# A change to a kernel

A Trainium2 kernel in raw Bass. Each change is traced through the code before it is run; then its result is given, and at the end why.

## The inputs

From the reference program:

~~~python
D_MODEL = 1024
BATCH = 1
SEQ = 512
DEPTH = 2
N_A_LAYERS = DEPTH // 2
N_B_LAYERS = DEPTH - N_A_LAYERS
EPS = 1e-6
CHUNK = 128
A_WIDTH = 2 * D_MODEL
A_GROUP_WIDTH = 256
A_GROUPS = A_WIDTH // A_GROUP_WIDTH
HEAD_DIM = 128
DILATED_GROUPS = ((128, 1), (512, 4), (2048, 16))
N_GROUPS = len(DILATED_GROUPS)
Q_HEADS_PER_GROUP = D_MODEL // HEAD_DIM
KV_HEADS_PER_GROUP = 2
Q_PER_KV = Q_HEADS_PER_GROUP // KV_HEADS_PER_GROUP
N_Q_HEADS = N_GROUPS * Q_HEADS_PER_GROUP
N_KV_HEADS = N_GROUPS * KV_HEADS_PER_GROUP
B_WIDTH = Q_HEADS_PER_GROUP * HEAD_DIM
BAND = 128
DEPTH_2 = 1
HEAD_DIM_2 = 64
FOX_HEADS = 8
DIFF_HEADS = 4
FOX_WIDTH = FOX_HEADS * HEAD_DIM_2
DIFF_WIDTH = DIFF_HEADS * 2 * HEAD_DIM_2
MIX_WIDTH = FOX_WIDTH + DIFF_WIDTH
IN_WIDTH = 3 * FOX_WIDTH + FOX_HEADS + 3 * DIFF_WIDTH
D_FF = ((8 * D_MODEL // 3 + 255) // 256) * 256
BLOCK_Q = 128
_drawn_inputs = setup_inputs
def setup_inputs(seed=0):
    out = dict(first_inputs(seed))
    for name, value in second_inputs(seed + 1).items():
        if name != "x":
            out[name + "_2"] = value
    return out
def setup_inputs(seed=0):
    import zlib
    import numpy as np
    out = dict(_drawn_inputs(seed))
    spreads = {}
    factors = {'a_ada_b': 8.0,
     'a_norm_g': 4.894,
     'a_sgu_g': 8.0,
     'a_b_spatial': 8.0,
     'kv_ada_b': 8.0,
     'kv_norm_g': 8.0,
     'k_norm_g': 8.0,
     'b_ada_b': 8.0,
     'b_norm_g': 8.0,
     'b_q_norm_g': 8.0,
     'ln1_g_2': 42.424,
     'ln2_g_2': 42.761,
     'b_f_2': 192.487,
     'fox_qk_g_2': 59.235,
     'diff_qk_g_2': 64.0,
     'diff_lam_2': 3.196,
     'diff_norm_g_2': 200.0}
    for name, (base, spread) in spreads.items():
        noise = np.random.default_rng([zlib.crc32(name.encode()), seed]).standard_normal(out[name].shape)
        drawn = base * np.exp(spread * noise) if base else spread * noise
        out[name] = __import__('jax').numpy.asarray(drawn.astype(out[name].dtype))
    for name, factor in factors.items():
        out[name] = (out[name] * factor).astype(out[name].dtype)
    return out
~~~

## The kernel

This version passes the check below. Parts that the changes do not touch are left out, as marked.

~~~python
import math
import numpy as np
import concourse.bass as bass
from concourse import mybir
from concourse.alu_op_type import AluOpType as ALU
F32 = mybir.dt.float32
F32R = mybir.dt.float32r
ACT = mybir.ActivationFunctionType
AX = mybir.AxisListType.X
P = 128
TOK = 512
TB = TOK // P
# ... lines 13 to 23 left out
FF1, FF2 = 16, 6
# ... lines 25 to 37 left out
W_DN2 = W_GU2 + FF2
W_END = W_DN2 + 4
# ... lines 40 to 78 left out
def program(nc, d):
# ... lines 80 to 90 left out
    KB = 1024
# ... lines 92 to 95 left out
    w_raw = [at(f"w_raw{s}", [P, 2048], take(8 * KB)) for s in range(2)]
# ... lines 97 to 109 left out
    w_hi = [at(f"w_hi{s}", [P, 2048], off_whi[s], F32R) for s in range(2)]
    w_lo = [at(f"w_lo{s}", [P, 2048], off_wlo[s], F32R) for s in range(2)]
# ... lines 112 to 228 left out
    def sem(name):
        return nc.alloc_semaphore(name)
# ... lines 231 to 233 left out
    w_loaded = [sem("w_loaded0"), sem("w_loaded1")]
# ... lines 235 to 242 left out
    hi_done, lo_done, lo_half_done = sem("hi_done"), sem("lo_done"), sem("lo_half_done")
    mm_done, acc_freed, v_gelu_done = sem("mm_done"), sem("acc_freed"), sem("v_gelu_done")
    gains_ready, ws_ready = sem("gains_ready"), sem("ws_ready")
    lam_part, lam_exp, lam_ready = sem("lam_part"), sem("lam_exp"), sem("lam_ready")
    sq_ready, sq_added, qsq_ready = sem("sq_ready"), sem("sq_added"), sem("qsq_ready")
    qlo_ready, half_zeroed, half_ready = sem("qlo_ready"), sem("half_zeroed"), sem("half_ready")
    sum_done, ln_done, y0_done, half_done = sem("sum_done"), sem("ln_done"), sem("y0_done"), sem("half_done")
    newton_done, rstd_done = sem("newton_done"), sem("rstd_done")
    gs_done, hx_done, hhi_done, hlo_done = sem("gs_done"), sem("hx_done"), sem("hhi_done"), sem("hlo_done")
    hx_start = sem("hx_start")
    xghi_done, xglo_done, shift_ready = sem("xghi_done"), sem("xglo_done"), sem("shift_ready")
    bias_done, bias_ready, pre_normed = sem("bias_done"), sem("bias_ready"), sem("pre_normed")
    v_sums_done, v_stat_dve, v_stat_act = sem("v_sums_done"), sem("v_stat_dve"), sem("v_stat_act")
    v_staged, mix_done, mix_freed = sem("v_staged"), sem("mix_done"), sem("mix_freed")
    gelu_done, tanh_done, uz_done = sem("gelu_done"), sem("tanh_done"), sem("uz_done")
    y_done, yhi_done, ylo_done = sem("y_done"), sem("yhi_done"), sem("ylo_done")
    qk_done, s_freed, max_done, exp_done = sem("qk_done"), sem("s_freed"), sem("max_done"), sem("exp_done")
    apart_done, spread_done, joint_step, far_ready, far_exp = sem("apart_done"), sem("spread_done"), sem("joint_step"), sem("far_ready"), sem("far_exp")
    p_ready, turn_done, v_placed = sem("p_ready"), sem("turn_done"), sem("v_placed")
    pt_act, pv_done = sem("pt_act"), sem("pv_done")
    z_exp, z_freed, z_part = sem("z_exp"), sem("z_freed"), sem("z_part")
    head_out, ybhi_done, yblo_done = sem("head_out"), sem("ybhi_done"), sem("yblo_done")
    wf_zeroed, wfhi_done, wflo_done, fg_done = sem("wf_zeroed"), sem("wfhi_done"), sem("wflo_done"), sem("fg_done")
    fgate_act, fgate_dve, c_masked_done, dist_scaled = sem("fgate_act"), sem("fgate_dve"), sem("c_masked_done"), sem("dist_scaled")
    cum_stored, c_row_loaded = sem("cum_stored"), sem("c_row_loaded")
# ... lines 268 to 273 stand in the diff
    def norm2(t, mi):
        return N_2 + 4 * t + max(0, t - 1) + mi
    def norm_d(a):
        return N_2 + (8, 13, 18, 19)[a]
    UNITS2 = [(kind, qb) for qb in range(TB) for kind in (2, 0, 1)]
    def ge(eng, semaphore, value):
        if not isinstance(value, int) or value > 0:
            eng.wait_ge(semaphore, value)
    V_CHUNKS = (*range(2, 8), *range(W_KV + 1, W_B, 2), *(W_Q2 + 3 * t + 2 for t in range(4)))
    def weights_at(u, par):
        if isinstance(u, int) and 2 * u + par in V_CHUNKS:
            return wv_hi[par], wv_lo[par]
        return w_hi[par], w_lo[par]
    def next_chunk(u, par):
        return (u, 1) if par == 0 else (u + 1, 0)
    def dilated(tile):
        return tile.rearrange("p (i r) -> p r i", r=4)
    def four(tile):
        return tile.rearrange("p (r i) -> p r i", r=4)
    def natural(tile, b):
        return four(tile)[:, :, 32 * b:32 * b + 32]
    TURNS = [[(0, P), (1, 0), (1, P), (2, 0)], [(2, P), (3, 0), (3, P)]]
    TURNS += [[(c, lo) for c in pair for lo in (2 * P, 3 * P)] for pair in ((0, 1), (2, 3))]
    def s_reads(u):
        before = sum(2 if kind == 2 else 1 for kind, qb in UNITS2[:u])
        return before, before % 2
    block = nc.Block()
    with block:
        @block.sync
        def _(sp):
            weights, ada_weights = d["weights"], d["ada"]
            def load(u, par, used=2048):
                src = weights[bass.ds(2 * u + par, 1), :, 0:used].rearrange("a p n -> p (a n)")
                sp.lower_ap_dma(src)
                ge(sp, lo_done, 2 * u + par - 3)
                sp.dma_start(w_raw[par][:, 0:used], src).then_inc(w_loaded[par], 16)
            def ada_row(k):
                src = ada_weights[bass.ds(k, 1), :, :].rearrange("a p n -> p (a n)")
                sp.lower_ap_dma(src)
                return src
            def ada_v_loads(u, par):
                for e in range(UNITS_V):
                    k = 2 * UNITS_V * u + UNITS_V * par + e
                    src = ada_row(k)
                    if isinstance(u, int) and k < UNITS_V:
                        sp.wait_ge(up_done, 12)
                    else:
                        sp.wait_ge(ada_done, k - 3)
                    sp.dma_start(ada_v[e][:, :], src).then_inc(ada_v_loaded[e], 16)
            def ada_loads(u, par):
                for e in range(UNITS_UZ):
                    k = 2 * UNITS_UZ * u + UNITS_UZ * par + e + FIRST_UZ_UNIT
                    src = ada_row(k)
                    if not (isinstance(u, int) and k < FIRST_UZ_UNIT + 2):
                        sp.wait_ge(ada_done, k - 1)
                    sp.dma_start(ada_raw[e][:, :], src).then_inc(ada_loaded[e], 16)
            def ada_out_loads(u, par):
                for e in range(UNITS_OUT):
                    k = 2 * UNITS_OUT * u + UNITS_OUT * par + e + FIRST_OUT_UNIT
                    src = ada_row(k)
                    if isinstance(u, int) and par == 0:
                        sp.wait_ge(ada_done, FIRST_OUT_UNIT - 1 + min(e, 1))
                        if e == 2:
                            sp.wait_ge(mix_done, AT)
                    else:
                        sp.wait_ge(ada_done, k - 3)
                    sp.dma_start(ada_out[e][:, :], src).then_inc(ada_out_loaded[e], 16)
            def ada_up_load(kt):
                if kt >= UP:
                    sp.wait_ge(up_done, 2 * (kt - UP) + 2)
                sp.dma_start(ada_up[kt % UP][:, :, :].rearrange("p e k -> p (e k)"), d["ada_first"][kt]).then_inc(ada_up_loaded[kt % UP], 16)
            sp.dma_start(c_in[:, :], d["c"]).then_inc(c_loaded, 16)
            for half in range(2):
                sp.dma_start(x[:, 4 * half:4 * half + 4, :], d["x"][:, 4 * half:4 * half + 4, :]).then_inc(x_loaded[half], 16)
            sp.dma_start(vecs[:, :], d["vecs"]).then_inc(vecs_loaded, 16)
            def first_load(half):
                for par in range(2):
                    part = slice(1024 * half, 1024 * half + 1024)
                    sp.dma_start(w_first[par][:, 4 * half:4 * half + 4, :].rearrange("p k n -> p (k n)"), weights[par][:, part])\
# ... lines 353 to 360 left out
            for par in range(2):
                load(1, par)
            ada_v_loads(0, 0)
            sp.dma_start(csil[1][:, :], d["c_2"][0].partition_broadcast(P)).then_inc(c2_loaded, 16)
            sp.dma_start(consts[:, :], d["tiles"]).then_inc(consts_loaded, 16)
            sp.dma_start(ws_t[:, :, :], d["spatial"]).then_inc(ws_loaded, 16)
            sp.dma_start(lam_rows[:, :], d["diff_lam_2"][0].rearrange("a b -> (a b)").partition_broadcast(P)).then_inc(small_loaded, 16)
            sp.dma_start(bf_col[:, :], d["b_f_2"].rearrange("a h -> h a")).then_inc(small_loaded, 16)
            sp.dma_start(wf_raw[:, :, :], d["forget"]).then_inc(small_loaded, 16)
            sp.dma_start(b_sp[:, :, :], d["a_b_spatial"][0].rearrange("g t -> (g t)").partition_broadcast(P)
                         .rearrange("p (g t) -> p g t", g=GROUPS)).then_inc(small_loaded, 16)
            load(2, 0)
            ada_v_loads(0, 1)
            load(2, 1)
            ada_v_loads(1, 0)
            ada_v_loads(1, 1)
            with sp.Fori(3, W_UZ // 2 + 1) as u:
                for par in range(2):
                    load(u, par)
                    ada_v_loads(u - 1, par)
            for par in range(2):
                load(W_UZ // 2 + 1, par)
                ada_loads(0, par)
            with sp.Fori(W_UZ // 2 + 2, W_OUTA // 2 + 1) as u:
                for par in range(2):
                    load(u, par)
                    ada_loads(u - W_UZ // 2 - 1, par)
            for par in range(2):
                load(W_OUTA // 2 + 1, par)
                ada_out_loads(0, par)
            with sp.Fori(W_OUTA // 2 + 2, W_KV // 2 + 1) as u:
                for par in range(2):
                    load(u, par)
                    ada_out_loads(u - W_OUTA // 2 - 1, par)
            for w in range(W_KV + 2, W_KV + 6):
                load(*divmod(w, 2))
            sp.wait_ge(acc_freed, 2 * W_KV - 12)
            for r in range(4):
                for b in range(4):
                    sp.dma_start(v_b[32 * r:32 * r + 32, b, 0:256], v_turn[32 * b:32 * b + 32, r, :]).then_inc(v_placed, 16)
            with sp.Fori(W_KV // 2 + 3, W_Q2 // 2) as u:
                for par in range(2):
                    load(u, par)
            with sp.Fori(W_Q2 // 2, W_DN2 // 2) as u:
# ... lines 405 to 410 stand in the diff
                sp.dma_start(d["out"][:, m, :], x[:, m, :]).then_inc(stored, 16)
            sp.wait_ge(stored, 16 * KT)
        @block.gpsimd
        def _(pool):
            def stage(j, par):
                ge(pool, mix_done, j - 1)
                nc.gpsimd.tensor_tensor(v_stage[par][:, :, :], v[:, :, bass.ds(j * P, P)],
                                        v_stat[:, 5, :].unsqueeze(2).broadcast_to([P, TB, P]), ALU.mult).then_inc(v_staged, 1)
            def sum_squares(k, total, tile):
                for m in range(1, KT - 1):
                    pool.wait_ge(sq_ready, 8 * k + m + 1)
                    if m > 1:
                        pool.wait_ge(sq_added, 6 * k + m - 1)
                    nc.gpsimd.tensor_tensor(total, tile(0) if m == 1 else total, tile(m), ALU.add).then_inc(sq_added, 1)
            nc.gpsimd.memset(one_row[:, :], 1.0).then_inc(one_ready, 1)
            nc.gpsimd.memset(idle[:, :].bitcast(F32), 0.0).then_inc(idle_ready, 1)
            nc.gpsimd.memset(half_r[:, :].bitcast(F32), 0.0).then_inc(half_zeroed, 1)
            nc.gpsimd.memset(eps_tile[:, :], EPS)
            nc.gpsimd.memset(ones_r[:, :].bitcast(F32), 1.0).then_inc(ones_ready, 1)
            pool.wait_ge(half_zeroed, 1)
            pool.wait_ge(ones_ready, 1)
            for e in range(2):
                if e:
                    pool.wait_ge(half_ready, 1)
                part = slice(64 * e, 64 * e + 64)
                nc.gpsimd.memset(half_r[part, part].bitcast(F32), 1.0).then_inc(half_ready, 1)
            pool.wait_ge(half_ready, 2)
            pool.wait_ge(v_stat_dve, 3)
            stage(0, 0)
            stage(1, 1)
            with pool.Fori(1, AT // 2) as i:
                for par in range(2):
                    stage(2 * i + par, par)
            sum_squares(1, sq_sum[:, :], lambda m: sq_a[m % 2][:, :])
            def quarters(m):
                pool.wait_ge(exp_done, 4 * m + 4)
                ge(pool, spread_done, m)
                stats = row_stat[:, 0, :, :].rearrange("p k n -> p (k n)").unsqueeze(1).broadcast_to([P, 4, 16])
                nc.gpsimd.tensor_tensor(row_apart[:, :, :], stats, own_quarter.unsqueeze(2).broadcast_to([P, 4, 16]), ALU.mult).then_inc(apart_done, 1)
            pool.wait_ge(blocks_loaded, 16)
            for m in range(QH):
                quarters(m)
            pool.wait_ge(pv_done, 4 * QH)
            nc.gpsimd.memset(wf_hi[:, :, :].bitcast(F32), 0.0).then_inc(wf_zeroed, 1)
# ... lines 455 to 460 stand in the diff
            def to_hi(u, par, used=2048):
                act.wait_ge(w_loaded[par], 16 * u)
                if not (isinstance(u, int) and 2 * u + par == 2):
                    act.wait_ge(mm_done, 4 * u + 2 * par - 2)
                nc.scalar.activation(weights_at(u, par)[0][:, 0:used], w_raw[par][:, 0:used], ACT.Copy).then_inc(hi_done, 1)
            def rstd_start(k, total, count, whole=False):
                act.wait_ge(sum_done, k + 1)
                ge(act, rstd_done if whole else newton_done, k)
                nc.scalar.activation(y0[:, :], total, ACT.Ln, scale=1.0 / count, bias=eps_col).then_inc(ln_done, 1)
                act.wait_ge(ln_done, k + 1)
                nc.scalar.activation(y0[:, :], y0[:, :], ACT.Exp, scale=-0.5).then_inc(y0_done, 1)
                act.wait_ge(y0_done, k + 1)
                if not whole:
                    act.wait_ge(rstd_done, k)
                nc.scalar.activation(y0_half[:, :], y0[:, :], ACT.Square, scale=math.sqrt(0.5 / count)).then_inc(half_done, 1)
            def square(src, hi, full, bias=0.0):
                nc.scalar.activation(hi[:, :], src[:, :], ACT.Square, bias=bias)
                nc.scalar.activation(full[:, :], src[:, :], ACT.Square, bias=bias).then_inc(qsq_ready, 1)
            def h_round(e, shift, dilate, kts=range(KT), h=h_hi):
                for kt in kts:
                    act.wait_ge(hx_done, 8 * e + kt + 1)
                    src, dst = hx[kt % 2][:, :], h[:, kt, :]
                    nc.scalar.activation(four(dst) if dilate else dst, dilated(src) if dilate else src, ACT.Identity,
                                         bias=mods[:, shift + kt:shift + kt + 1]).then_inc(hhi_done, 1)
            def x_round(i, m, dilate=False):
                act.wait_ge(gs_done, (1, 3, 4)[i])
                if dilate:
                    nc.scalar.activation(four(h_hi[:, m, :]), dilated(x[:, m, :]), ACT.Identity, scale=gscale[:, m:m + 1]).then_inc(xghi_done, 1)
                else:
                    nc.scalar.activation(xg_hi[:, m, :], x[:, m, :], ACT.Identity, scale=gscale[:, m:m + 1]).then_inc(xghi_done, 1)
# ... lines 491 to 503 left out
            for kt in range(KT):
                if kt == KT - 1:
                    to_hi(1, 0)
# ... lines 507 to 509 left out
                nc.scalar.activation(h_full[:, kt, :], x_n[:, kt, :], ACT.Identity, bias=shift, scale=gain).then_inc(hx_done, 1)
                act.wait_ge(hx_done, kt + 1)
                nc.scalar.activation(h_hi[:, kt, :], h_full[:, kt, :], ACT.Copy).then_inc(hhi_done, 1)
# ... lines 513 to 531 left out
            to_hi(1, 1)
# ... lines 533 to 535 left out
            to_hi(2, 0)
            v_chunk(1, 0)
            v_chunk(1, 1)
            for u in range(2, W_UZ // 2):
                for par in range(2):
                    to_hi(*next_chunk(u, par))
# ... lines 542 to 544 left out
            nc.scalar.activation(v_stat[:, 1, :], v_stat[:, 0, :], ACT.Ln, scale=1.0 / AW, bias=eps_col).then_inc(v_stat_act, 1)
            act.wait_ge(v_stat_act, 1)
            nc.scalar.activation(v_stat[:, 2, :], v_stat[:, 1, :], ACT.Exp, scale=-0.5).then_inc(v_stat_act, 1)
            act.wait_ge(v_stat_act, 2)
            nc.scalar.activation(v_stat[:, 3, :], v_stat[:, 2, :], ACT.Square, scale=math.sqrt(0.5 / AW)).then_inc(v_stat_act, 1)
            act.wait_ge(lam_part, 2)
            nc.scalar.activation(lam_two[:, :], lam_two[:, :], ACT.Exp).then_inc(lam_exp, 1)
            def uz_pair(u):
                j = 2 * u - W_UZ
                for par in range(2):
                    to_hi(*next_chunk(u, par))
# ... lines 556 to 560 left out
                    nc.scalar.activation(tanh_z[:, :], G[2 * par + 1][:, :], ACT.Tanh, scale=0.5).then_inc(tanh_done, 1)
                    act.wait_ge(y_done, j + par + 1)
                    nc.scalar.activation(y_hi[:, j + par, :], mixed[par][:, :], ACT.Copy).then_inc(yhi_done, 1)
# ... lines 564 to 569 left out
            for m in range(KT):
                to_hi(*divmod(W_OUTA + m + 1, 2))
                if m == KT - 1:
                    to_hi(W_KV // 2, 1)
# ... lines 574 to 577 left out
            to_hi(W_KV // 2 + 1, 0)
# ... lines 579 to 582 left out
            to_hi(W_KV // 2 + 1, 1)
            rstd_start(N_K, NB[:, :], P, True)
            rstd_start(N_K + 1, NB[:, :], P)
            for c in range(1, NKV // 2):
                u = W_KV // 2 + c
                for par in range(2):
                    tiles = (4 * c + 2 * par - 4, 4 * c + 2 * par - 3)
                    if (c, par) != (1, 0):
                        to_hi(*next_chunk(u, par))
# ... lines 592 to 602 left out
            def head(n, p, mho, attend, project):
# ... lines 604 to 607 left out
                def z_start():
                    act.wait_ge(mm_done, 2 * w0)
                    act.wait_ge(acc_freed, 2 * w0 - 17)
                    nc.scalar.activation(z_t[:, :], G[1][:, :], ACT.Exp, scale=-1.0).then_inc(z_exp, 1)
                    if not (isinstance(n, int) and n < 3):
                        act.wait_ge(head_out, n - 2)
                    nc.scalar.activation(z_b[1 - p][:, :], G[1][:, :], ACT.Copy).then_inc(z_freed, 1)
# ... lines 615 to 624 left out
                def turn_copy(m, c):
# ... lines 626 to 628 left out
                    nc.scalar.activation(p_t[c % 2][:, 0:width], (T0, T1)[c % 2][:, 0:width], ACT.Copy).then_inc(pt_act, 1)
# ... lines 630 to 640 left out
                if project:
                    to_hi(u0, 1)
                else:
                    to_hi(*divmod(W_OUTB + 1, 2))
# ... lines 645 to 654 left out
                if project:
                    squares(1)
                    rstd_start(k + 1, NB[:, :], P)
                    to_hi(u0 + 1, 0)
# ... lines 659 to 664 left out
            def out_round(n, p, mho):
                act.wait_ge(head_out, n - 1)
                nc.scalar.activation(yb_hi[:, mho + 4 * p, :], yb[:, :], ACT.Copy).then_inc(ybhi_done, 1)
# ... lines 668 to 676 left out
            for c in range(4):
                if c < 3:
                    to_hi(*divmod(W_OUTB + c + 2, 2))
                else:
                    act.wait_ge(wf_zeroed, 2)
                    act.wait_ge(small_loaded, 64)
                    nc.scalar.activation(wf_hi[:, :, 0:8], wf_raw[:, :, :], ACT.Copy).then_inc(wfhi_done, 1)
                for m in (2 * c, 2 * c + 1):
                    if m == KT - 1:
                        to_hi(*divmod(W_Q2 + 1, 2))
# ... lines 687 to 701 left out
            nc.scalar.activation(gate_exp[:, :], gate_abs[:, :], ACT.Exp, scale=-1.0).then_inc(fgate_act, 1)
            to_hi(*divmod(W_Q2 + 2, 2))
# ... lines 704 to 709 left out
            def turn2_copy(n):
                act.wait_ge(turn2_done, n + 1)
                width = (UNITS2[n % 12][1] + 1) * P
                nc.scalar.activation(pt_2[n % 3][:, 0:width], T0[:, 0:width], ACT.Copy).then_inc(pt2_done, 1)
            def fox_round(a):
                act.wait_ge(pv2_done, 12 * a + 12)
                nc.scalar.activation(m_hi[:, a, :], AD[:, :], ACT.Copy).then_inc(mhi_done, 1)
# ... lines 717 to 721 left out
            def diff_round(a):
                act.wait_ge(rstd_done, norm_d(a) + 1)
                nc.scalar.activation(m_hi[:, 4 + a, :], d_out[:, :], ACT.Copy).then_inc(mhi_done, 1)
# ... lines 725 to 734 left out
            to_hi(*divmod(W_Q2 + 3, 2))
# ... lines 736 to 738 left out
            for t in range(1, 5):
# ... lines 740 to 742 left out
                for u in range(12):
# ... lines 744 to 746 left out
                    if project and u == 8:
                        to_hi(*divmod(w0 + 3, 2))
# ... lines 749 to 752 left out
                    for e in range(sets):
                        ex = nc.scalar.activation(s_2[n % 3][:, e, 0:width], s_2[n % 3][:, e, 0:width], ACT.Exp, scale=-1.0,
# ... lines 755 to 762 left out
                    if t == 4 and u == 5:
                        to_hi(*divmod(W_OUT2 + 1, 2))
                    if project and u == 1:
                        to_hi(*divmod(w0 + 1, 2))
# ... lines 767 to 775 left out
                    if project and u == 4:
                        to_hi(*divmod(w0 + 2, 2))
# ... lines 778 to 783 left out
            for c in range(4):
                if c < 3:
                    to_hi(*divmod(W_OUT2 + c + 2, 2))
                for m in (2 * c, 2 * c + 1):
                    if m == KT - 1:
                        to_hi(W_GU1 // 2, 1)
# ... lines 790 to 793 left out
            to_hi(W_GU1 // 2 + 1, 0)
            def gate_up(u, f, par, first):
                shifted = isinstance(u, int) and par == 0
                if shifted:
                    act.wait_ge(pre_normed, 4)
                    nc.scalar.activation(tanh_g[0][:, :], pre[0][:, :], ACT.Tanh).then_inc(tanhg_done, 1)
                else:
                    if not isinstance(u, int):
                        to_hi(*next_chunk(u, par))
                    act.wait_ge(mm_done, 4 * u + 2 * par + 1)
                    ge(act, gulo_done, f + first - 1)
                    nc.scalar.activation(tanh_g[par][:, :], G[2 * par][:, :], ACT.Tanh, scale=0.5).then_inc(tanhg_done, 1)
                if shifted:
                    act.wait_ge(pre_normed, 6)
                else:
                    act.wait_ge(acc_freed, 4 * u + 2 * par - 14)
                nc.scalar.activation(gu_hi[:, f, :], gu[par][:, :], ACT.Copy).then_inc(guhi_done, 1)
            for par in range(2):
                gate_up(W_GU1 // 2, par, par, 0)
            with act.Fori(W_GU1 // 2 + 1, W_DN1 // 2) as u:
                for par in range(2):
                    gate_up(u, 2 * (u - W_GU1 // 2) + par, par, 0)
            with act.Fori(W_DN1 // 2, W_GU2 // 2) as u:
                for par in range(2):
                    to_hi(*next_chunk(u, par))
# ... lines 819 to 826 stand in the diff
                return tile.bitcast(F32)
            def stt(out, in0, scalar, in1, op0, op1, **more):
                return nc.vector.scalar_tensor_tensor(out, in0, scalar, in1, op0, op1, **more)
            def to_lo(u, par, used=2048):
                dve.wait_ge(hi_done, 2 * u + par - 1)
                ge(dve, lo_done, 2 * u + par - 2)
                hi, lo = weights_at(u, par)
                nc.vector.tensor_tensor(lo[:, 0:used], w_raw[par][:, 0:used], f32(hi[:, 0:used]), ALU.subtract).then_inc(lo_done, 1)
            def to_lo_half(u, par, half):
                dve.wait_ge(hi_done, 2 * u + par - 1)
                dve.wait_ge(lo_done, 2 * u + par - 2)
                part = slice(1024 * half, 1024 * half + 1024)
                return nc.vector.tensor_tensor(w_lo[par][:, part], w_raw[par][:, part], f32(w_hi[par][:, part]), ALU.subtract)
            def unit(k, tile, cond):
                stt(tile[:, :], tile[:, :], 1.0, csil[cond][:, :], ALU.mult, ALU.mult,
                    accum_out=mods[:, bass.ds(k + FIRST_MODS, 1)]).then_inc(ada_done, 1)
            def ada_v_units(u, par):
                for e in range(UNITS_V):
                    dve.wait_ge(ada_v_loaded[e], 16 * (2 * u + par + 1))
                    unit(2 * UNITS_V * u + UNITS_V * par + e, ada_v[e], 0)
            def ada_units(j, cond):
                for e in range(UNITS_UZ):
# ... lines 849 to 854 left out
            def add_bias(lo, hi):
                dve.wait_ge(ada_done, hi - FIRST_MODS)
                nc.vector.tensor_tensor(mods[:, lo:hi], mods[:, lo:hi], mod_bias[:, lo:hi], ALU.add).then_inc(mods_ready, 1)
            def gain(e, scale, g, have):
                dve.wait_ge(mods_ready, have)
                dve.wait_ge(hx_done, 8 * e)
                stt(gscale[:, :], mods[:, scale:scale + 8], 1.0, vecs[:, g:g + 8], ALU.add, ALU.mult).then_inc(gs_done, 1)
                dve.wait_ge(gs_done, e)
            def rstd_end(k, total, count, rstd=rstd):
                dve.wait_ge(half_done, k + 1)
                stt(y0_half[:, :], total, count * EPS, y0_half[:, :], ALU.add, ALU.mult).then_inc(newton_done, 1)
# ... lines 866 to 874 left out
            def newton(k, count):
                dve.wait_ge(half_done, k + 1)
                stt(y0_half[:, :], NB[:, :], count * EPS, y0_half[:, :], ALU.add, ALU.mult).then_inc(newton_done, 1)
# ... lines 878 to 880 left out
            def shifted(out, acc, shift, gain, seen):
                nc.vector.tensor_scalar(out, acc, shift, gain, ALU.add, ALU.mult).then_inc(pre_normed, 1)
# ... lines 883 to 886 left out
            def x_norm(k, e, first):
# ... lines 888 to 891 left out
                stt(y0_half[:, :], NB[:, :], DM * EPS, y0_half[:, :], ALU.add, ALU.mult).then_inc(newton_done, 1)
# ... lines 893 to 897 left out
            def h_rest(e, kt, shift, dilate, h=(h_hi, h_lo)):
# ... lines 899 to 902 left out
                stt(lo, src, mods[:, shift + kt:shift + kt + 1], hi, ALU.add, ALU.subtract).then_inc(hlo_done, 1)
# ... lines 904 to 923 left out
            def shift_sum(i, n):
                dve.wait_ge(bias_done, i + 1)
                sums = AD[:, 0:2 * n].rearrange("p (h e) -> p h e", e=2)
                nc.vector.tensor_reduce(w_shift[:, 0:n], sums, AX, ALU.add).then_inc(bias_ready, 1)
# ... lines 928 to 933 left out
            def update_x(m, acc, gate, mm, n, dilate=False):
                dve.wait_ge(mm_done, mm)
                xm = dilated(x[:, m, :]) if dilate else x[:, m, :]
                stt(xm, four(acc) if dilate else acc, mods[:, bass.ds(m + gate, 1)], xm, ALU.mult, ALU.add).then_inc(acc_freed, n)
            def up_unit(kt):
# ... lines 939 to 944 left out
                nc.vector.tensor_tensor(mods[:, pair], mods[:, pair], mod_bias[:, pair], ALU.add).then_inc(up_out, 1)
                dve.wait_ge(up_out, kt + 1)
                stt(gscale[:, kt:kt + 1], mods[:, SCALE_A + 2 * kt:SCALE_A + 2 * kt + 1], 1.0, vecs[:, G_A + kt:G_A + kt + 1],
                    ALU.add, ALU.mult).then_inc(gsa_done, 1)
            for i in range(KT // 2):
                dve.wait_ge(sq_ready, 2 * i + 2)
                nc.vector.tensor_tensor(sq_first[2 * i][:, :], sq_first[2 * i][:, :], sq_first[2 * i + 1][:, :], ALU.add)\
# ... lines 952 to 966 left out
            to_lo(1, 0)
# ... lines 968 to 971 left out
            to_lo(1, 1)
# ... lines 973 to 981 left out
            to_lo(2, 0)
            ada_v_units(1, 0)
            ada_v_units(1, 1)
            for u in range(2, W_UZ // 2):
                for par in range(2):
                    to_lo(*next_chunk(u, par))
                    ada_v_units(u, par)
            dve.wait_ge(v_sums_done, 2 * GROUPS)
            nc.vector.tensor_reduce(v_stat[:, 0, :], v_sums[:, :, :], AX, ALU.add).then_inc(v_stat_dve, 1)
            dve.wait_ge(v_stat_act, 3)
            dve.wait_ge(v_stat_dve, 1)
            stt(v_stat[:, 4, :], v_stat[:, 0, :], AW * EPS, v_stat[:, 3, :], ALU.add, ALU.mult).then_inc(v_stat_dve, 1)
# ... lines 994 to 996 left out
            stt(neg_lam[:, :], lam_two[:, 1:2], -LAM_INIT, lam_two[:, 0:1], ALU.add, ALU.subtract).then_inc(lam_ready, 1)
            def uz_pair(u, cond):
                jj = 2 * u - W_UZ
                g = u - W_UZ // 2
                for par in range(2):
                    j = jj + par
                    to_lo(*next_chunk(u, par))
# ... lines 1004 to 1006 left out
                    stt(tanh_z[:, :], tanh_z[:, :], 1.0, G[2 * par + 1][:, :], ALU.add, ALU.mult).then_inc(acc_freed, 2)
# ... lines 1008 to 1011 left out
                    stt(mix, (T0, T1)[par][:, :].rearrange("p (c t) -> p c t", c=TB), vecs[:, bass.ds(j + G_SGU, 1)],
                        b_sp[:, bass.ds(g, 1), :].broadcast_to([P, TB, P]), ALU.mult, ALU.add).then_inc(mix_freed, 1)
# ... lines 1014 to 1031 left out
            for m in range(KT):
                u, par = divmod(W_OUTA + m, 2)
                ada_out_units(m, (0, 1))
                to_lo(*next_chunk(u, par))
# ... lines 1036 to 1039 left out
            to_lo(W_KV // 2, 1)
# ... lines 1041 to 1048 left out
            to_lo(W_KV // 2 + 1, 0)
# ... lines 1050 to 1059 left out
            for par in range(2):
                if par == 1:
                    to_lo(W_KV // 2 + 1, 1)
# ... lines 1063 to 1065 left out
            for c in range(1, NKV // 2):
                u = W_KV // 2 + c
                for par in range(2):
                    tiles = (4 * c + 2 * par - 4, 4 * c + 2 * par - 3)
                    if (c, par) != (1, 0):
                        to_lo(*next_chunk(u, par))
# ... lines 1072 to 1099 left out
            def head(n, p, mh, mho, attend, project):
# ... lines 1101 to 1107 left out
                def z_bound():
                    dve.wait_ge(z_exp, n)
                    nc.vector.tensor_scalar(z_t[:, :], z_t[:, :], FAR, 1.0, ALU.min, ALU.add).then_inc(z_part, 1)
# ... lines 1111 to 1118 left out
                def logits(c):
# ... lines 1120 to 1126 left out
                    stt(s_b[c][:, lo:256], bias_blocks[:, lo:256], slope(0), bank[:, lo:256], ALU.mult, ALU.add)
                    for g in (1, 2):
                        s = slice(P * (g + 1), P * (g + 2))
                        last = stt(s_b[c][:, s], bias_blocks[:, s], slope(g), bank[:, s], ALU.mult, ALU.add)
# ... lines 1131 to 1140 left out
                def joint_max():
# ... lines 1142 to 1146 left out
                    for side in range(2):
                        nc.vector.tensor_reduce(row_stat[:, 1, :, 4 * side:4 * side + 4].rearrange("p k e -> p e k"), spread_by[:, 1 - side], AX, ALU.add).then_inc(joint_step, 1)
# ... lines 1149 to 1153 left out
                def joint_weight():
# ... lines 1155 to 1157 left out
                    nc.vector.tensor_tensor(row_sum[:, :], row_far[:, 0, :], row_far[:, 1, :], ALU.add).then_inc(joint_step, 1)
# ... lines 1159 to 1189 left out
                if first:
                    to_lo(u0, 1)
                if attend:
                    joint_max()
                if project:
                    if not first:
                        to_lo(u0, 1)
# ... lines 1197 to 1224 left out
                if project:
                    if not attend:
                        to_lo(u0 + 1, 0)
# ... lines 1228 to 1230 left out
                    if attend:
                        to_lo(u0 + 1, 0)
                else:
                    z_divide(1, 2)
                    z_gate(2)
                    to_lo(*divmod(W_OUTB + 1, 2))
# ... lines 1237 to 1249 left out
            for c in range(4):
# ... lines 1251 to 1258 left out
                if c < 3:
                    to_lo(*divmod(w + 2, 2))
            x_rest(1, KT - 2)
            to_lo(*divmod(W_Q2 + 1, 2))
# ... lines 1263 to 1270 left out
            nc.vector.tensor_scalar(gate_min[:, :], T0[0:8, :], bf_col[:, :], 0.0, ALU.add, ALU.min).then_inc(fgate_dve, 1)
# ... lines 1272 to 1274 left out
            to_lo(*divmod(W_Q2 + 2, 2))
# ... lines 1276 to 1283 left out
            nc.vector.tensor_tensor_scan(cum[:, :], gate_one[:, :], gate_log[:, :], 0.0, ALU.mult, ALU.add).then_inc(fgate_dve, 1)
# ... lines 1285 to 1297 left out
            def least(out, score, bias, start, value):
                return nc.vector.tensor_tensor_reduce(out, score, bias, -1.0, start, ALU.add, ALU.min, value)
            def mask_rows(a):
                mask = consts[:, K_MASK:K_MASK + P].unsqueeze(1).broadcast_to([P, TB, P])
                for kind in range(2):
                    nc.vector.tensor_tensor(c_masked[2 * a + kind][:, :].rearrange("p (b k) -> p b k", b=TB),
                                            c_row[2 * a + kind].rearrange("p (b k) -> p b k", b=TB), mask, ALU.add)\
                        .then_inc(c_masked_done, 1)
            def logits2(n):
                a, u = divmod(n, 12)
# ... lines 1308 to 1330 left out
            def weights2(n):
                a, u = divmod(n, 12)
# ... lines 1333 to 1342 left out
                else:
# ... lines 1344 to 1346 left out
                    stt(p1, s_2[n % 3][:, 1, 0:width], lam_inv[:, 0:1], p1, ALU.mult, ALU.add).then_inc(p2_ready, 1)
# ... lines 1348 to 1357 left out
            to_lo(*divmod(W_Q2 + 3, 2))
# ... lines 1359 to 1365 left out
            for t in range(1, 5):
# ... lines 1367 to 1369 left out
                for u in range(13):
# ... lines 1371 to 1388 left out
                    if project and u in (2, 12):
                        to_lo(*divmod(w0 + (1 if u == 2 else 3), 2))
# ... lines 1391 to 1402 left out
                    if project and u == 6:
                        to_lo(*divmod(w0 + 2, 2))
# ... lines 1405 to 1408 left out
            to_lo_half(*divmod(W_OUT2 + 1, 2), 0).then_inc(lo_half_done, 1)
            weights2(47)
            to_lo_half(*divmod(W_OUT2 + 1, 2), 1).then_inc(lo_done, 1)
# ... lines 1412 to 1418 left out
            for c in range(4):
# ... lines 1420 to 1424 left out
                if c < 3:
                    to_lo(*divmod(w + 2, 2))
                    x_rest(2, 2 * c)
            x_rest(2, KT - 2)
            to_lo(W_GU1 // 2, 1)
# ... lines 1430 to 1432 left out
            def gate_up_first():
# ... lines 1434 to 1436 left out
                to_lo(W_GU1 // 2 + 1, 0)
                dve.wait_ge(bias_ready, 3)
                dve.wait_ge(acc_freed, 2 * W_GU1 - 14)
                nc.vector.tensor_scalar(pre[0][:, :], pre[0][:, :], w_shift[:, 0:1], 0.5, ALU.add, ALU.mult).then_inc(pre_normed, 1)
                dve.wait_ge(pre_normed, 4)
                dve.wait_ge(tanhg_done, 1)
                stt(tanh_g[0][:, :], tanh_g[0][:, :], 1.0, pre[0][:, :], ALU.add, ALU.mult).then_inc(pre_normed, 1)
                dve.wait_ge(pre_normed, 5)
                stt(gu[0][:, :], pre[1][:, :], w_shift[:, 1:2], tanh_g[0][:, :], ALU.add, ALU.mult).then_inc(pre_normed, 1)
                dve.wait_ge(guhi_done, 1)
                nc.vector.tensor_tensor(gu_lo[:, 0, :], gu[0][:, :], f32(gu_hi[:, 0, :]), ALU.subtract).then_inc(gulo_done, 1)
            def gate_up(u, f, par, first):
                if not isinstance(u, int):
                    to_lo(*next_chunk(u, par))
                dve.wait_ge(tanhg_done, f + first + 1)
                stt(tanh_g[par][:, :], tanh_g[par][:, :], 1.0, G[2 * par][:, :], ALU.add, ALU.mult).then_inc(acc_freed, 1)
                dve.wait_ge(mm_done, 4 * u + 2 * par + 2)
                dve.wait_ge(acc_freed, 4 * u + 2 * par - 15)
                stt(gu[par][:, :], tanh_g[par][:, :], 0.5, G[2 * par + 1][:, :], ALU.mult, ALU.mult).then_inc(acc_freed, 1)
                dve.wait_ge(guhi_done, f + first + 1)
                nc.vector.tensor_tensor(gu_lo[:, f, :], gu[par][:, :], f32(gu_hi[:, f, :]), ALU.subtract).then_inc(gulo_done, 1)
            gate_up_first()
            gate_up(W_GU1 // 2, 1, 1, 0)
            with dve.Fori(W_GU1 // 2 + 1, W_DN1 // 2) as u:
                for par in range(2):
                    gate_up(u, 2 * (u - W_GU1 // 2) + par, par, 0)
            with dve.Fori(W_DN1 // 2, W_GU2 // 2) as u:
                for par in range(2):
                    to_lo(*next_chunk(u, par))
                    update_x(2 * (u - W_DN1 // 2) + par, G[2 * par][:, :], GATE_2, 4 * u + 2 * par + 2, 2)
            with dve.Fori(W_GU2 // 2, W_DN2 // 2) as u:
                for par in range(2):
# ... lines 1469 to 1476 stand in the diff
        def _(pe):
            def mm(out, lhsT, rhs, start, stop):
                return nc.tensor.matmul(out, lhsT, rhs, start=start, stop=stop)
            def split(out, parts, n, pieces):
                for kt in pieces:
                    a_hi, a_lo, b_hi, b_lo = parts(kt)
                    mm(out, a_hi, b_hi, kt == 0, False)
                    mm(out, a_hi, b_lo, False, False)
                    last = mm(out, a_lo, b_hi, False, kt == n - 1)
                return last
            def columns(out, par, half, kts, hi, lo_kt, pieces=None):
                n = 256 if kts <= KT else P
                wh = w_hi[par][:, 0:kts * n].rearrange("p (k n) -> p k n", k=kts)
                wl = w_lo[par][:, 0:kts * n].rearrange("p (k n) -> p k n", k=kts)
                for kt in pieces or range(kts):
                    a_hi, a_lo = wh[:, kt, P * half:P * half + P], wl[:, kt, P * half:P * half + P]
                    mm(out, a_hi, hi[:, kt, :], kt == 0, False)
                    mm(out, a_hi, lo_kt(kt), False, False)
                    last = mm(out, a_lo, hi[:, kt, :], False, kt == kts - 1)
                return last
            def h_lo_of(kt):
                return h_lo[:, kt, :]
# ... lines 1499 to 1503 left out
            def chunk_ready(u, par):
                pe.wait_ge(lo_done, 2 * u + par - 1)
# ... lines 1506 to 1515 left out
            def shift_bias(i, par, halves, kts):
                pe.wait_ge(shift_ready, 2 * i + 2)
                wh = w_hi[par][:, :].rearrange("p (k n) -> p k n", k=KT)
                wl = w_lo[par][:, :].rearrange("p (k n) -> p k n", k=KT)
# ... lines 1520 to 1526 left out
            def raw_chunk(i, w, halves, hi, lo_kt, freed, k, norm, sq=sq):
                chunk_ready(*divmod(w, 2))
# ... lines 1529 to 1555 left out
            def v_pair(u, first=False):
                for par in range(2):
                    chunk_ready(u, par)
# ... lines 1559 to 1590 left out
            def uz_pair(u):
                jj = 2 * u - W_UZ
                for par in range(2):
                    j = jj + par
                    chunk_ready(u, par)
# ... lines 1596 to 1610 left out
            def out_a(u, first=False):
                for par in range(2):
                    m = 2 * u - W_OUTA + par
                    chunk_ready(u, par)
# ... lines 1615 to 1632 left out
            for c in range(NKV // 2):
# ... lines 1634 to 1636 left out
                else:
                    chunk_ready(w // 2, 0)
# ... lines 1639 to 1649 left out
                if c == 0:
                    chunk_ready(w // 2, 1)
# ... lines 1652 to 1660 left out
                chunk_ready(w // 2, 1)
# ... lines 1662 to 1668 left out
            def head(n, p, attend, project, prior):
# ... lines 1670 to 1673 left out
                def piece(mi):
                    if mi % 2 == 0:
                        chunk_ready(u0, mi // 2)
# ... lines 1677 to 1765 left out
            def values(m, q, c):
# ... lines 1767 to 1769 left out
                for n, (tile, lo) in enumerate(TURNS[c]):
                    weights = p_t[c % 2][:, P * n:P * n + P]
                    if c < 2:
                        last = mm(natural(AD[:, :], tile), v_b[:, tile - 1 + lo // P, P * q:P * q + P], weights, (c, n) == (0, 0), False)
                    else:
                        g = lo // P - 1
                        last = mm(AD[:, P * tile:P * tile + P], v_b[:, tile, P * (2 * g + q):P * (2 * g + q + 1)], weights, False, (c, n) == (3, 3))
# ... lines 1777 to 1779 left out
            def early_output(half, kts, heads):
                chunk_ready(*divmod(W_OUTB, 2))
# ... lines 1782 to 1797 left out
            def output(w0, hi, lo_kt, lo_made, rest, early, between=None):
                late = tuple(kt for kt in range(KT) if kt not in early)
                for c, kts in ((1, early), *((0, (kt,)) for kt in rest), (1, late), (2, range(KT)), (3, range(KT))):
# ... lines 1801 to 1803 left out
                    else:
                        chunk_ready(*divmod(w, 2))
                    if c == 0:
                        pe.wait_ge(lo_made, KT - len(rest) + rest.index(kts[0]) + 1)
                    for half in range(2):
                        if c >= 2:
                            pe.wait_ge(acc_freed, 2 * w + half - 19)
                        if between and c == 1 and kts is early and half == 0:
                            columns(G[2 * (w % 2) + half][:, :], w % 2, half, KT, hi, lo_kt, kts[:2])
                            between()
                            chunk_ready(*divmod(w, 2))
# ... lines 1815 to 1833 left out
            def scores2(n):
                a, u = divmod(n, 12)
# ... lines 1836 to 1853 left out
            def values2(n):
                a, u = divmod(n, 12)
# ... lines 1856 to 1950 left out
            def gate_up(u):
                for par in range(2):
                    chunk_ready(u, par)
# ... lines 1954 to 1959 left out
            chunk_ready(W_GU1 // 2, 1)
            for half in range(2):
                pe.wait_ge(acc_freed, 2 * W_GU1 + half - 17)
            for kt in range(KT):
                h_ready(4, kt)
                for half in range(2):
                    last = columns(G[2 + half][:, :], 1, half, KT, h_hi, h_lo_of, (kt,))
                    if kt == KT - 1:
                        last.then_inc(mm_done, 1)
            with pe.Fori(W_GU1 // 2 + 1, W_DN1 // 2) as u:
                gate_up(u)
            def down(u, first=False):
                for par in range(2):
                    chunk_ready(u, par)
                    pe.wait_ge(acc_freed, 4 * u + 2 * par - 18)
                    for piece in (range(FF1 - 2), range(FF1 - 2, FF1)):
                        if first and par == 0:
                            pe.wait_ge(gulo_done, piece[-1] + 1)
                        last = columns(G[2 * par][:, :], par, 0, FF1, gu_hi, gu_lo_of, piece)
                    last.then_inc(mm_done, 2)
            down(W_DN1 // 2, True)
            with pe.Fori(W_DN1 // 2 + 1, W_GU2 // 2) as u:
                down(u)
# ... lines 1983 to 1989 stand in the diff
                    if w == W_DN2:
                        pe.wait_ge(gulo_done, FF1 + piece[-1] + 1)
                    for half in range(2):
                        last = columns(G[2 * (w % 2) + half][:, :], w % 2, half, FF2, gu_hi, gu_lo_of, piece)
                        if piece[-1] == FF2 - 1:
                            last.then_inc(mm_done, 1)
INPUTS = ["c", "c_2", "a_b_spatial", "diff_lam_2", "b_f_2"]
def layout(inputs):
    src = {name: np.asarray(a) for name, a in inputs.items()}
    def kn(w):
        return w.reshape(-1, P, w.shape[1]).transpose(1, 0, 2)
    w_in_a, w_out_a, w_kv = kn(src["a_w_in"][0]), kn(src["a_w_out"][0]), kn(src["w_kv"])
    w_in_b, w_out_b = kn(src["b_w_in"][0]), kn(src["b_w_out"][0])
    w_in_2, w_out_2 = kn(src["w_in_2"][0]), kn(src["w_out_2"][0])
    w_gate, w_up, w_down = kn(src["w_gate_2"][0]), kn(src["w_up_2"][0]), kn(src["w_down_2"][0])
    chunks = []
    def span(w, lo, n=256):
        chunks.append([w[:, :, lo:lo + n]])
    def pair(wa, a, wb, b):
        chunks.append([wa[:, :, a:a + P], wb[:, :, b:b + P]])
    def gate_up(first, n):
        for f in range(first, first + n):
# ... lines 2012 to 2037 left out
    gate_up(FF1, FF2)
    for c in range(4):
        span(w_down[:, FF1:], 256 * c)
    weights = np.zeros((W_END, P, 2048), np.float32)
    for w, parts in enumerate(chunks):
        tile = np.concatenate(parts, axis=2)
        weights[w, :, 0:tile.shape[1] * tile.shape[2]] = tile.reshape(P, -1)
# ... lines 2045 to 2054 left out
    arrays.update(weights=weights, ada=np.stack(ada[FIRST_MODS:]), ada_first=ada_first, vecs=np.concatenate(rows, axis=0).T, tiles=tiles, blocks=blocks,
# ... lines 2056 to 2068 left out
~~~

## The check

Each version is built for the chip and then run in the instruction-level simulator with its race detector on. The run must end, and the outputs must be finite and agree with the reference within bounds. A version can fail by a data race, a semaphore race, a deadlock, NaN or inf, wrong values, a read of memory that it has not written, or a refusal by the build. The simulator fills memory that was never written with NaN and refuses most reads of bytes that still belong to an earlier tile.

## Change 1, to the kernel above

~~~diff
--- before.py
+++ after.py
@@ -268,6 +268,7 @@
     qk2_done, s2_freed, max2_part, exp2_done = sem("qk2_done"), sem("s2_freed"), sem("max2_part"), sem("exp2_done")
     inv2_done, p2_ready, turn2_done, pt2_done, pv2_done = sem("inv2_done"), sem("p2_ready"), sem("turn2_done"), sem("pt2_done"), sem("pv2_done")
     mhi_done, mlo_done, diff_freed = sem("mhi_done"), sem("mlo_done"), sem("diff_freed")
+    neg_done, rest_added = sem("neg_done"), sem("rest_added")
     tanhg_done, gz_done, guhi_done, gulo_done = sem("tanhg_done"), sem("gz_done"), sem("guhi_done"), sem("gulo_done")
     N_X0, N_X1, N_K, N_Q, N_X2, N_2 = 0, 1, 2, 8, 32, 33
     N_X3 = N_2 + 20
@@ -405,6 +406,8 @@
                 for par in range(2):
                     load(u, par)
             for w in range(W_DN2, W_END):
+                if w == W_END - 1:
+                    sp.wait_ge(rest_added, 16)
                 load(*divmod(w, 2), FF2 * 256)
             for m in range(KT):
                 sp.wait_ge(acc_freed, 2 * W_DN2 - 15 + m)
@@ -455,6 +458,10 @@
             nc.gpsimd.memset(wf_lo[:, :, :].bitcast(F32), 0.0).then_inc(wf_zeroed, 1)
             sum_squares(2, sq_sum[:, :], lambda m: sq[m % 2][:, :])
             sum_squares(3, sq_sum[:, :], lambda m: sq[m % 2][:, :])
+            used = FF2 * 256
+            for w in range(W_DN2 + 1, W_END):
+                pool.wait_ge(neg_done, w - W_DN2)
+                pool.dma_start(w_lo[w % 2][:, 0:used].bitcast(F32), w_raw[w % 2][:, 0:used], accum_op=ALU.add).then_inc(rest_added, 16)
         @block.scalar
         def _(act):
             eps_col = eps_tile[:, :]
@@ -819,8 +826,11 @@
             with act.Fori(W_GU2 // 2, W_DN2 // 2) as u:
                 for par in range(2):
                     gate_up(u, 2 * (u - W_GU2 // 2) + par, par, FF1)
+            used = FF2 * 256
             for w in range(W_DN2 + 1, W_END):
-                to_hi(*divmod(w, 2), FF2 * 256)
+                to_hi(*divmod(w, 2), used)
+                act.wait_ge(hi_done, w - 1)
+                nc.scalar.activation(w_lo[w % 2][:, 0:used], w_hi[w % 2][:, 0:used].bitcast(F32), ACT.Copy, scale=-1.0).then_inc(neg_done, 1)
         @block.vector
         def _(dve):
             def f32(tile):
@@ -1469,8 +1479,6 @@
                     gate_up(u, 2 * (u - W_GU2 // 2) + par, par, FF1)
             for c in range(4):
                 w = W_DN2 + c
-                if c < 3:
-                    to_lo(*divmod(w + 1, 2), FF2 * 256)
                 for half in range(2):
                     update_x(2 * c + half, G[2 * (w % 2) + half][:, :], GATE_2, 2 * w + half + 1, 1)
         @block.tensor
@@ -1983,7 +1991,10 @@
             with pe.Fori(W_GU2 // 2, W_DN2 // 2) as u:
                 gate_up(u)
             for w in range(W_DN2, W_END):
-                chunk_ready(*divmod(w, 2))
+                if w == W_DN2:
+                    chunk_ready(*divmod(w, 2))
+                else:
+                    pe.wait_ge(rest_added, 16 * (w - W_DN2))
                 for half in range(2):
                     pe.wait_ge(acc_freed, 2 * w + half - 19)
                 for piece in (range(FF2 - 2), range(FF2 - 2, FF2)) if w == W_DN2 else (range(FF2),):
~~~

### Trace

1. The hunks, in order.
- Semaphores `neg_done` and `rest_added` are allocated.
- SP: before the load of chunk `W_END - 1`, `sp.wait_ge(rest_added, 16)` is added. `load` itself is unaltered.
- Pool: for w = W_DN2+1 to W_DN2+3, it waits for `neg_done` and issues an accumulating DMA from `w_raw[w % 2]` into `w_lo[w % 2]`, columns 0:1536, with `rest_added` += 16.
- ACT: after each tail `to_hi`, it waits for `hi_done` and writes `-w_hi` to `w_lo`, with `neg_done` += 1.
- DVE: the tail `to_lo` for chunks W_DN2+1 to W_DN2+3 goes, together with its `hi_done` and `lo_done` waits and its three `lo_done` increments.
- PE: chunk W_DN2 keeps `chunk_ready`. The later three wait for `rest_added` at 16, 32 and 48.

2. Arithmetic of the new low part. ACT writes -hi over `w_lo`, then the DMA adds raw, giving raw - hi, the value that `to_lo` made. The width is FF2 * 256 = 6 * 256 = 1536 columns, inside 2048. At FF2 = 6, `weights_at` is called with integer u, so chunk membership in `V_CHUNKS` must be tested: those are chunks 2 to 7, the W_KV group and the W_Q2 group, all before W_DN2. So `w_hi` and `w_lo` are the right tiles, and each byte the DMA adds to was first written under that name by ACT.

3. Legality. The accumulate is issued from `pool`, and the Trainium skill (DMA: Bandwidth & Descriptors) puts per-element accumulation on the GpSimd path only. Both ends are SBUF and both are viewed as F32, so no cast arises. Writing an F32R tile through an F32 bitcast already occurs with `ones_r`. Nothing printed makes this a refusal.

4. Is ACT's write to `w_lo` ordered after PE's last read of that slot? For w, the `to_hi` before it waits for `mm_done` 4u+2par-2 = 2w-2. Each chunk adds two, so 2w-2 means that chunk w-2 is finished. For w = W_DN2+1 this is chunk W_DN2-1, the last user of `w_lo[1]`. The read of `w_hi` is held by `hi_done` >= w-1, which is the count after chunk w. The Pool DMA then follows `neg_done` 1, 2, 3. This place closes.

5. Numbering of `lo_done`. `to_lo` for chunk w waits for `lo_done` w-2 and adds one. `chunk_ready` for chunk w waits for w-1. Chunk 2 therefore leaves 1, and chunk w leaves w-1. The split `to_lo_half` adds one to `lo_done` only in its second half, so it fits the same count. An extra increment anywhere would make `chunk_ready` pass one chunk too early.

6. Who makes the last `lo_done` increments after the change? In DVE's last Fori, `range(W_GU2 // 2, W_DN2 // 2)`, `gate_up` calls `to_lo(*next_chunk(u, par))`, since u is not an int there. First trip: chunks W_GU2+1 and W_GU2+2. Last trip, u = W_DN2/2 - 1: par 0 gives chunk W_DN2-1, par 1 gives chunk W_DN2. The count ends at W_DN2-1. The loop `for c in range(4)` afterwards now only calls `update_x`, which increments `acc_freed`. ACT and Pool increment `neg_done` and `rest_added`, never `lo_done`.

7. Does every SP load still get its `lo_done`? `load` contains `ge(sp, lo_done, 2 * u + par - 3)`. The tail loop gives:
- w = W_DN2: waits W_DN2-3, left by chunk W_DN2-2.
- w = W_DN2+1: waits W_DN2-2, left by chunk W_DN2-1.
- w = W_DN2+2: waits W_DN2-1, left by chunk W_DN2, still made by DVE.
- w = W_DN2+3 = W_END-1: the new `rest_added` 16 can be met, then `load` waits for `lo_done` >= W_DN2.
The last value was the increment of the removed `to_lo` for chunk W_DN2+1. `ge` skips only an integer that is not positive, and this one is large. The semaphore stays at W_DN2-1 for ever.

8. Consequences. SP never issues the last load. ACT's `to_hi` for W_END-1 waits for `w_loaded[1]` >= 16 * u without end, so `neg_done` stays at 2. Pool waits for 3, PE waits for `rest_added` 48, and DVE waits for the last `mm_done`. SP also stands before its output stores. The hang is the same on every schedule.

9. Is `rest_added` itself sound? The DMA for W_DN2+1 follows `neg_done` 1, and the one for W_DN2+2 follows `neg_done` 2. The second negation requires `mm_done` 2*W_DN2+2, which is chunk W_DN2 done, not chunk W_DN2+1. Pool does not wait for its first DMA before issuing the second. Both can be in flight, and the Trainium skill (DMA: Bandwidth & Descriptors) warns that a wait of 16 can then be filled by parts of both. So PE's and SP's waits for 16 are open to a mixture. In time, the first DMA has all of chunk W_DN2's matmuls to land in, so the overlap is possible rather than certain, though a detector that goes by ordering alone could report it earlier.

10. Does load W_DN2+2 into `w_raw[0]` cross anything? Its previous reader is DVE's `to_lo` of chunk W_DN2, covered by W_DN2-1, with ACT's read before it through `hi_done`. It closes.

11. Weighing. The unmeetable wait in `load` for chunk W_END-1 is certain on every schedule. The shared `rest_added` is the second fault and depends on overlap or on the detector's strictness. The forecast is a hang: SP waiting for `lo_done` = W_DN2 while it stands at W_DN2-1.

Verdict before the run: it deadlocks (chance of passing: 2 in 100).

### Result

The version failed with a semaphore race.

~~~text
SemaphoreRace: Pool (I-829) increments semaphore 230:rest_added from 16 to 32 and is not ordered after SP (I-684)'s wait for it >= 16, which can be met by Pool (I-827) (incremented it to 16) and also by this update: on hardware the wait may pass after either.
~~~

## Trying a fix

Step 9 found this race: Pool's I-829 (chunk W_DN2+2) raises rest_added from 16 to 32, unordered after I-827, whose 16 SP's I-684 awaits. Pool must await its previous DMA. Step 7's unmeetable lo_done wait also needs removal for chunk W_END-1, where rest_added 16 protects w_raw[1].

~~~diff
--- before.py
+++ after.py
@@ -307,5 +307,6 @@
                 src = weights[bass.ds(2 * u + par, 1), :, 0:used].rearrange("a p n -> p (a n)")
                 sp.lower_ap_dma(src)
-                ge(sp, lo_done, 2 * u + par - 3)
+                if not (isinstance(u, int) and 2 * u + par == W_END - 1):
+                    ge(sp, lo_done, 2 * u + par - 3)
                 sp.dma_start(w_raw[par][:, 0:used], src).then_inc(w_loaded[par], 16)
             def ada_row(k):
@@ -462,4 +463,5 @@
             for w in range(W_DN2 + 1, W_END):
                 pool.wait_ge(neg_done, w - W_DN2)
+                ge(pool, rest_added, 16 * (w - W_DN2 - 1))
                 pool.dma_start(w_lo[w % 2][:, 0:used].bitcast(F32), w_raw[w % 2][:, 0:used], accum_op=ALU.add).then_inc(rest_added, 16)
         @block.scalar
~~~

Pool now waits for 16 and 32 before its second and third accumulates, so each later increment follows those that SP and PE counted. The last load overwrites w_raw[1] after the DMA reader and, through neg_done, ACT's reader. All four loads, three negations and rest_added 48 become reachable. The remaining risk is the numerical effect of leaving an F32 sum in the F32R tile, or a second ordering fault at an omitted line; neither seems likely. Chance of passing: 86 in 100.

The patched version passed the check.

The passing run confirms that the two hunks together remove the reported race and that the version ends with correct values; it was not run on a chip. Neither hunk was tested alone. The patch cures the ordering but gives up overlap between each accumulate and the next. "Pool must await its previous DMA" is too strong: a semaphore per slot would also order the counts. No further place to mend shows in the printed code.

## Why change 1 failed

An increment that a wait did not count is safe when ordered after the wait, or after the increments counted; here it was neither. Before the change, DVE's `to_lo` increments came one by one, each held by the `lo_done` count before it.

A chip is exposed too. The Trainium skill (DMA: Bandwidth & Descriptors) says two in-flight DMAs can fill one count with parts of both, so PE could read an unfinished `w_lo[1]`.

The trace in hindsight. Step 9 had the reported fault, including SP's wait. Step 11 ranked it below the hang because it "depends on overlap or on the detector's strictness". That left open whether the detector needs real overlap, though step 9 had allowed for one that goes by ordering alone; the missing order exists on every schedule. Step 8's "The hang is the same on every schedule" was not set against time: `pool.wait_ge(neg_done, w - W_DN2)` lets the second DMA run without the last load, so its increment comes before the run can stall.

The hang in step 7 recounts correctly, but no run reached it: the race ended the first run, and the patched version exempts chunk W_END-1 from the `lo_done` wait in `load`.

Step 9 did not follow PE's wait for 32: of PE's work the third DMA needs only chunk W_DN2+1's matmuls, so it too would be unordered with that wait if the hang let it be issued. No message names that pair, and Pool's wait for 32 in the patched version orders it.

To carry over. When several instructions increment one semaphore, check for each partial-count wait that every increment it does not count is ordered after that wait, or after the increments that it counted. If an unordered increment can be reached before a certain hang, expect the semaphore race to be reported first.
